# A change to a kernel

A Trainium2 kernel in raw Bass. Each change is traced through the code before it is run; then its result is given, and at the end why.

## The inputs

From the reference program:

~~~python
D_MODEL = 2048
BATCH = 1
SEQ = 256
DEPTH = 1
HEAD_DIM = 128
SB_HEADS = 8
DSA_HEADS = 8
IDX_HEADS = 16
IDX_DIM = 64
TOPK_MAX = 256
D_FF = 5632
CONV_WIDTH = 3
Q_BLOCK = 128
ROPE_THETA = 10000.0
NORM_EPS = 1e-6
N_MOD = 6
SB_WIDTH = SB_HEADS * HEAD_DIM
DSA_WIDTH = DSA_HEADS * HEAD_DIM
IDX_Q_WIDTH = IDX_HEADS * IDX_DIM
IN_SPLIT_SIZES = (SB_WIDTH, SB_WIDTH, SB_WIDTH, DSA_WIDTH, DSA_WIDTH, DSA_WIDTH,
                  IDX_Q_WIDTH, IDX_DIM, IDX_HEADS, D_MODEL, D_MODEL)
IN_WIDTH = 3 * SB_WIDTH + 3 * DSA_WIDTH + IDX_Q_WIDTH + IDX_DIM + IDX_HEADS + 2 * D_MODEL
N_META = 16
CONV_W = D_MODEL // 2
N_CONV_GROUPS = 16
CONV_K = 3
RWKV_W = D_MODEL // 2
HEAD_N = 64
N_RWKV_HEADS = RWKV_W // HEAD_N
DECAY_LORA = 96
AAA_LORA = 96
GATE_LORA = 256
FFN_K = 3
RMS_EPS = 1e-6
GN_EPS = 64e-5
DECAY_SCALE = math.exp(-0.5)
CONV_COLS = 3 * CONV_W
RWKV_COLS = 3 * RWKV_W + DECAY_LORA + AAA_LORA + GATE_LORA
IN_COLS = CONV_COLS + RWKV_COLS
def setup_inputs(seed=0):
    out = dict(first_inputs(seed))
    for name, value in second_inputs(seed + 1).items():
        if name != "x":
            out[name + "_2"] = value
    return out
def setup_inputs(seed=0):
    import zlib
    import numpy as np
    out = dict(_drawn_inputs(seed))
    spreads = {}
    factors = {'conv_b': 4.674,
     'w_decay_up_2': 8.0,
     'a_up_2': 3.4,
     'k_k_2': 8.0,
     'ln_x_w_2': 2.995,
     'ln_x_b_2': 7.735}
    for name, (base, spread) in spreads.items():
        noise = np.random.default_rng([zlib.crc32(name.encode()), seed]).standard_normal(out[name].shape)
        drawn = base * np.exp(spread * noise) if base else spread * noise
        out[name] = jnp.asarray(drawn.astype(out[name].dtype))
    for name, factor in factors.items():
        out[name] = (out[name] * factor).astype(out[name].dtype)
    return out
~~~

## The kernel

This version passes the check below. Parts that the changes do not touch are left out, as marked.

~~~python
import math
from contextlib import ExitStack
import numpy as np
import concourse.bass as bass
from concourse import mybir
F32 = mybir.dt.float32
F32R = mybir.dt.float32r
I32 = mybir.dt.int32
ACT = mybir.ActivationFunctionType
ALU = mybir.AluOpType
AX = mybir.AxisListType.X
P = 128
# ... lines 13 to 15 left out
T = 256
META = 16
# ... lines 18 to 25 left out
KH = KD // 2
# ... lines 27 to 36 left out
MIX_AT = META - HALO
CONV_AT = MIX_AT - HALO
NMIX = NT - MIX_AT
# ... lines 40 to 46 left out
BIG = 1e30
C = 64
NG = 5
MID = C // 2
# ... lines 51 to 73 left out
CONSTS = [("ident", P), ("tri", P), ("heads", P), ("past", 384), ("seen", 384), ("invf", 2), ("sign", 2), ("pick", 30),
          ("causal", P), ("first", C), ("first_turned", C), ("halves", C)] + [(f"level{b}", C) for b in LEVELS]
# ... lines 76 to 84 left out
CROSSED = ("up", "rkv", "up2")
# ... lines 86 to 92 left out
    at, where = 0, {}
# ... lines 94 to 98 left out
    count, before = [0] * NSLOT, {}
    for name, iters, units, slots, dmas in STREAM:
        before[name] = list(count)
# ... lines 102 to 105 left out
    count, before = 0, {}
    for name, iters, units, _, _ in STREAM:
        before[name] = count
# ... lines 109 to 114 left out
class Steps:
# ... lines 116 to 132 left out
    def mark(self, ins):
        self.n += 1
        ins.then_inc(self.sem, 1)
    def wait(self):
        self.eng.wait_ge(self.sem, self.base + self.i * self.per + self.n)
    def __call__(self, ins):
        self.mark(ins)
# ... lines 140 to 152 left out
def build(nc, A, out):
    before, unit0 = landed_before(), units_before()
    with ExitStack() as ctx:
# ... lines 156 to 164 left out
        bank = ctx.enter_context(nc.psum_tensor("bank", [P, 8, 512], F32))
# ... lines 166 to 216 left out
        def const(name):
            lo, hi = cw[name]
            return consts[:, lo:hi]
# ... lines 220 to 283 left out
        nm_ready, w1_done, w1_ready, tt_done, tt_ready, g_done, g_ready, tok_done, tok_ready = (
            sem(n) for n in ("nm_ready", "w1_done", "w1_ready", "tt_done", "tt_ready", "g_done", "g_ready", "tok_done", "tok_ready"))
        xl_done, xl_ready, um_done, um_ready, q_done, q_ready, r2_done, r2_ready, s_half, s_sum, hop_done, h_ready, y_done, y_read = (
            sem(n) for n in ("xl_done", "xl_ready", "um_done", "um_ready", "q_done", "q_ready", "r2_done", "r2_ready", "s_half",
                             "s_sum", "hop_done", "h_ready", "y_done", "y_read"))
# ... lines 289 to 303 left out
        def round_half(phase, u, i, h, n=SLOT):
# ... lines 305 to 308 left out
            nc.scalar.activation(half_of(whi, u, h, n), ring[:, u % PLAN[phase][3], h * n // 2:(h + 1) * n // 2], ACT.Copy)\
# ... lines 310 to 341 left out
        def round_x(phase, u, i, srcs):
# ... lines 343 to 347 left out
            for src in srcs:
                n = src.shape[-1]
                last = nc.scalar.activation(xhi[:, u % 2, at:at + n], src, ACT.Copy)
# ... lines 351 to 395 left out
        past, seen = const("past"), const("seen")
# ... lines 397 to 416 left out
        tiles = work[:, 0:7 * KW * NT].rearrange("p (k t) -> p k t", k=7 * KW)
        R_AT, K_AT, V_AT, A_AT = KW, 2 * KW, 3 * KW, 6 * KW
        B_AT = 5 * KW
        NL0, NL1, KL0, KL1, XA, tB, tK, tV, G0, G1, TT0, TT1 = carve(
            (8, P), (8, P), (8, P), (8, P), (8, P), (512,), (512,), (512,), (8, C), (8, C), (8, C), (8, C), of=mats)
        NLs, KLs, Gs, TTs = (NL0, NL1), (KL0, KL1), (G0, G1), (TT0, TT1)
        W1, NM0, NM1, UM, QT, R2, yM, H1, Ep, rkr, Hg = carve(
            (8, C), (8, C), (8, C), (8, P), (2, 4, C), (2, 4, C), (8, C), (KW, C), (2, T), (2, NT),
            (NG - 2, 2, C), of=spare)
        raM, bM, kM, vM = carve((8, 2, C), (8, C), (8, C), (8, C), of=ring[:, 0:2, :].rearrange("p a n -> p (a n)"))
        NMs = (NM0, NM1)
        NL_meta, TT_meta, G_meta = carve((8, P), (8, C), (8, C), of=ring[:, 2, :])
        NM_meta, = carve((8, C), of=ring[:, 3, :])
        def NL(g):
            return NLs[g % 2] if g else NL_meta
        def TT(g):
            return TTs[g % 2] if g else TT_meta
        def GG(g):
            return Gs[g % 2] if g else G_meta
        def NM(n):
            return NMs[n % 2] if n else NM_meta
        mixT, tok_squares = tiles[:, 2 * KW:4 * KW, :], tiles[:, 4 * KW:6 * KW, :]
        first_inverse = tiles[:, 4 * KW, 0:T]
        spare_const = consts[:, cw["past"][0]:cw["seen"][1]]
        per_token, per_token2 = spare_const[:, 0:NT], spare_const[:, NT:2 * NT]
        zt = bs
        halves_of_p = [slice(0, C), slice(C, P)]
        def combos(g):
            if g == 0:
# ... lines 446 to 451 stand in the diff
            return l if g == 0 else META_LEVELS - 1 + (len(LEVELS) - 1) * (g - 1) + l
        def hop_at(g, n):
            return 1 + (NG - 2) * (g - 1) + n
        def levels(g):
            return META_LEVELS if g == 0 else len(LEVELS)
        def bonus_bank(g, p):
            return 5 + 2 * p if g == 1 else 3 + p
        def pairs_of(at, g):
            return slice(at + 2 * (g - 1), at + 2 * g)
        def by_slot(x, s):
            return x.rearrange("p a (b s t) -> p a b s t", b=2, s=2)[:, :, :, s, :]
        def of_head(m, h):
            return m.rearrange("p (q h) t -> p q h t", h=2)[:, :, h, :]
        def pick_heads(j):
            return const("pick")[:, 14 - 2 * j:14 - 2 * j + RH]
        def all8(x):
            return x.rearrange("p a t -> p (a t)")
# ... lines 469 to 477 left out
        def _(sp):
# ... lines 479 to 573 left out
            free[0] = free[1] = (tok_done, 4)
# ... lines 575 to 598 left out
        def square_tiles(n, ks, src, ready=None):
# ... lines 600 to 626 left out
        def hand_act(n, shift=None, before_last=None):
            m = handed["act"]
            handed["act"] += 1
            for k in range(KD):
# ... lines 631 to 633 left out
                if shift is None:
                    ins = nc.scalar.activation(hhi[:, k, 0:n], hT[:, k, 0:n], ACT.Copy)
                else:
                    ins = nc.scalar.activation(hhi[:, k, 0:n], hT[:, k, 0:n], ACT.Identity, bias=shift[:, k:k + 1])
                ins.then_inc(h_hi, 1)
# ... lines 639 to 649 left out
        def _(pe):
# ... lines 651 to 673 left out
            def halves(quarter, k=KH):
                return range(quarter % 2 * (k // 2), (quarter % 2 + 1) * (k // 2))
            def project(phase, n, i, token_major, dst, between=None):
                for quarter in range(4):
# ... lines 678 to 682 left out
                    for t in range(2):
                        tt = slice(t * P, (t + 1) * P)
                        for k in halves(quarter):
                            kk_ = half * KH + k
                            to, start, stop = bank[:, dst, t * T:(t + 1) * T], kk_ == 0 and t == 0, half == 1 and k == KH - 1
# ... lines 688 to 691 left out
                            last = threefold(to, a, b, start, stop)
# ... lines 693 to 707 left out
            def sb_sums(i):
                for e in range(2):
                    pe.wait_ge(sp_done, i * 2 + (e - 1))
                    sp_ = s_e[:, e, :]
                    nc.tensor.matmul(bank[:, 6 + e, 0:T], const("tri"), sp_[:, 0:T], start=True, stop=False)
                    nc.tensor.matmul(bank[:, 6 + e, P:T], ones[:], sp_[:, T:384], start=False, stop=True)
                    nc.tensor.matmul(bank[:, 6 + e, T:384], const("tri"), sp_[:, T:384], start=True, stop=True)\
# ... lines 715 to 760 left out
            for s in range(4):
                pe.wait_ge(*qi_free[s])
                for quarter in range(4):
# ... lines 764 to 766 left out
                    for t in range(2):
                        for k in halves(quarter):
# ... lines 769 to 775 left out
                if s == 0:
                    sb_values(4)
                    pe.wait_ge(wi_copied, 1)
                    for t in range(2):
                        last = nc.tensor.transpose(bank[:, 4, t * IDX_HEADS:(t + 1) * IDX_HEADS], head_weights[:, t * P:(t + 1) * P],
                                                   const("ident")[0:IDX_HEADS, 0:IDX_HEADS])
# ... lines 782 to 790 left out
            def dsa_turns(i):
                for e in range(2):
                    pe.wait_ge(probs_done, i * 2 + (e - 1))
                    for n in range(3):
                        last = nc.tensor.transpose(bank[:, 6 + e, n * P:(n + 1) * P], s_c[:, e, n * P:(n + 1) * P],
                                                   const("ident"))
# ... lines 797 to 822 left out
            def merge(i):
# ... lines 824 to 827 left out
                for quarter in range(4):
# ... lines 829 to 831 left out
                    for t in range(2):
                        for k in halves(quarter):
# ... lines 834 to 841 left out
                for s, b in enumerate((OUT_A, OUT_B)):
# ... lines 843 to 845 left out
                    for h in range(2):
# ... lines 847 to 850 left out
                        for t in range(2):
                            for k in halves(h):
# ... lines 853 to 857 left out
            def quarter_of_pair(phase, s, u, quarter, i, rhs, width, free, wide=False):
# ... lines 859 to 872 left out
                if by_tile:
                    for k in halves(quarter):
# ... lines 875 to 877 left out
                else:
                    for t in range(2):
                        if quarter == 0 and t:
                            free(2 * s + 1)
                        for k in halves(quarter):
# ... lines 883 to 921 left out
            def turn_res(quarter):
# ... lines 923 to 926 left out
                for b in range(2):
                    for n in range(4):
                        t, f = quarter // 2, 4 * (quarter % 2 * 2 + b) + n
                        last = nc.tensor.transpose(bank[:, 6 + b, n * P:(n + 1) * P], x1[:, f, t * P:(t + 1) * P], const("ident"))
# ... lines 931 to 986 left out
            def beside_conv2(k):
# ... lines 988 to 1005 left out
                if 24 <= k < 24 + KW:
# ... lines 1007 to 1012 left out
                    for e in range(2):
                        last = nc.tensor.matmul(bank[e * RN:(e + 1) * RN, 6 + j % 2, 0:NT],
                                                const("ident")[0:RH, 2 * j + e:2 * j + e + 1].to_broadcast([RH, RN]), per_head,
# ... lines 1016 to 1026 left out
            rows = halves_of_p
            def mm(out_ap, a, b, start=True, stop=True):
                return nc.tensor.matmul(out_ap, a, b, start=start, stop=stop, skip_group_check=True)
            def stationary(src, pad, i, e, a, g):
                return pad[rows[e], i, :] if g == 0 else tiles[rows[e], src + i, a:a + C]
            def both(i, e, a, g):
                if g == 0:
                    return raM[rows[e], i, :, :].rearrange("p a t -> p (a t)")
                return tiles[rows[e], R_AT + i:A_AT + i + 1:A_AT - R_AT, a:a + C]
            def gram_nb(g, b0=3):
                for j, i, c, e, s, a in combos(g):
                    o = bank[rows[s], b0 + j % 2, j // 2 * P:(j // 2 + 1) * P]
                    if g:
                        o = o.rearrange("p (a t) -> p a t", a=2)
                    last = mm(o, stationary(B_AT, bM, i, e, a, g), both(i, e, a, g))
                last.then_inc(nb_done, 1)
            def gram_kb(g, b0=3):
                for j, i, c, e, s, a in combos(g):
                    o = bank[rows[s], b0 + j % 2, j // 2 * P:(j // 2 + 1) * P]
                    if g:
                        o = o.rearrange("p (a t) -> p a t", a=2)
                    last = mm(o, stationary(K_AT, kM, i, e, a, g), both(i, e, a, g))
                last.then_inc(kb_done, 1)
            def gram_nt(g, b0):
# ... lines 1051 to 1088 stand in the diff
            def r2(g):
                for j, i, c, e, s, a in combos(g):
                    last = mm(bank[rows[e], 3 + s, head_cols(j // 2)], UM[rows[s], j, C:P], NL(g)[rows[s], j, 0:C])
                last.then_inc(r2_done, 1)
            def outer(g, j, i, c, e, s, start):
                p = i if g == 0 else 2 * c + j // 4
                o = bank[rows[e], 5, head_cols(p)]
                mm(o, tK[rows[s], head_cols(j)], tV[rows[s], head_cols(j)], start=start, stop=False)
                return mm(o, tB[rows[s], head_cols(j)], UM[rows[s], j, 0:C], start=False)
            def own(g, j, e, s, start):
                o = bank[rows[e], 6 + (s if g else 0), head_cols(j // 2 if g else j)]
                mm(o, tV[rows[s], head_cols(j)], KLs[g % 2][rows[s], j, 0:C], start=start, stop=False)
                return mm(o, UM[rows[s], j, 0:C], NL(g)[rows[s], j, 0:C], start=False)
            def sums(g):
                pe.wait_ge(um_ready, 2 * g + 2)
                if g == 0:
                    for j, i, c, e, s, a in combos(g):
                        last = outer(g, j, i, c, e, s, j == 0)
                    last.then_inc(s_sum, 1)
                    for j, i, c, e, s, a in combos(g):
# ... lines 1109 to 1112 left out
                for half in range(2):
                    if half:
                        pe.wait_ge(s_half, g)
                    at = [x for x in combos(g) if x[4] == half and x[2] < NG - 2]
                    rest = [x for x in combos(g) if x[4] != half]
# ... lines 1118 to 1123 left out
            def state(g, c, i, e):
                return H1[rows[e], i, :] if c == 0 else Hg[rows[e], c - 1, i % 2, :]
            def hop(g, n):
# ... lines 1127 to 1132 left out
                for j, i, c, e, s, a in combos(g):
                    if c == n:
                        last = mm(bank[rows[e], 5, head_cols(2 * c + j // 4)], QT[rows[e], s, j // 2, :], state(g, c, i, e), start=False)
                last.then_inc(hop_done, 1)
            def carried(g):
                pe.wait_ge(r2_ready, g)
                pe.wait_ge(h_ready, hop_at(g, NG - 2))
                for j, i, c, e, s, a in combos(g):
                    last = mm(bank[rows[e], 6 + s, head_cols(j // 2)], state(g, c, i, e), R2[rows[e], s, j // 2, :], start=False)
                last.then_inc(y_done, 1)
            def bonus(g):
                if g > 1:
                    pe.wait_ge(tt_set, g + 1)
                    pe.wait_ge(tok_ready, 4 * g)
                for p in range(2):
                    last = nc.tensor.matmul(bank[:, bonus_bank(g, p), 0:NT], const("heads"), rkr[:, p, :], start=True, stop=True)
                last.then_inc(bonus_done, 1)
            def widen(g, l):
                n = level_at(g, l)
                pe.wait_ge(nm_ready, n + 1)
                if l == 0:
                    pe.wait_ge(tt_set, g + 1)
# ... lines 1155 to 1161 stand in the diff
                pe.wait_ge(w1_ready, n + 1)
                if l == 0:
                    pe.wait_ge(g_set, g + 1)
                else:
# ... lines 1166 to 1188 stand in the diff
                        pe.wait_ge((b_copied, c_copied, x_read)[q // 2], i * 2 + (q % 2 - 1))
                    elif q < 4:
                        pe.wait_ge(evac["lora"], q + 1)
                    else:
                        pe.wait_ge(evac["rkv"], 2 * KW + q + 1)
                for s in range(3):
                    pair_of_tiles("conv2", s, i, hx[:, :, :, CONV_AT:NT], NCONV, conv_bank, between=lambda quarter: beside_conv2(12 * i + 4 * s + quarter))
            phase_end(pe, 15, meet=False)
            widen(0, 0)
            pe.wait_ge(kb_ready, 1)
            deepen(0, 0)
            pe.wait_ge(x_read, KW)
            to_tokens(0, 5, B_AT, bM)
            pe.wait_ge(nb_ready, 1)
            to_tokens(0, 6, K_AT, kM)
            widen(0, 1)
            pe.wait_ge(exps_done, 1)
            to_tokens(0, 7, V_AT, vM)
            pe.wait_ge(tok_ready, 1)
            to_tokens(0, 5, A_AT, raM[:, :, 1, :])
# ... lines 1209 to 1215 left out
            pe.wait_ge(tok_ready, 4)
# ... lines 1217 to 1219 left out
            def after(g):
                if g == NG - 1:
                    pe.wait_ge(tok_ready, 4 * g + 4)
# ... lines 1223 to 1225 left out
            for g in range(1, NG):
# ... lines 1227 to 1238 left out
                widen(g, 2)
                sums(h)
                deepen(g, 2)
                if h:
                    pe.wait_ge(r2_ready, h)
                if more:
                    pe.wait_ge(feat_done, n + 1)
                    gram_nb(n)
                if h:
                    hop(h, 0)
                widen(g, 3)
                if more:
                    pe.wait_ge(nb_ready, n + 1)
                    gram_kb(n)
                deepen(g, 3)
                if h:
                    hop(h, 1)
                if more:
# ... lines 1257 to 1269 stand in the diff
                    bonus(n)
            gup = ring[:, 3, 0:2 * W].rearrange("p (k n) -> p k n", k=2)
            def gates(js):
                for j in js:
                    if j >= 3:
                        pe.wait_ge(centred, j - 2)
                    products(bank[:, j % 3, 0:NMIX], [(gup[:, k, j * P:(j + 1) * P], gd[:, k, MIX_AT:NT]) for k in range(2)])\
                        .then_inc(gate_tiles, 1)
            def means(js, at=0):
                for j in js:
                    pe.wait_ge(gate_copied, j + 1)
                    nc.tensor.matmul(bank[:, at + j % 3, 0:NMIX], const("heads"), y_tail[:, j, :], start=True, stop=True)\
                        .then_inc(mean_raw, 1)
            h = NG - 1
            after(h)
            um(h)
            pe.wait_ge(lora_landed, 48)
            gates(range(3))
            qt(h)
            r2(h)
            pe.wait_ge(y_read, NG - 1)
# ... lines 1291 to 1306 left out
            for j in range(KW):
                for e in range(2):
                    last = nc.tensor.matmul(bank[e * RN:(e + 1) * RN, j, 0:NMIX],
                                            const("ident")[0:RH, 2 * j + e:2 * j + e + 1].to_broadcast([RH, RN]), y_heads,
# ... lines 1311 to 1348 left out
        def _(act):
# ... lines 1350 to 1366 left out
            for k in range(KD):
                if k:
                    round_unit("ga", k, 0)
                if k == 2:
                    act.wait_ge(c_ready, 1)
                    for n in range(2):
                        nc.scalar.activation(c_chunk[n], c_all[:, n * LATE:(n + 1) * LATE], ACT.Copy).then_inc(c_ready, 1)
# ... lines 1374 to 1395 left out
            def attended(i, o_sem, yT):
                act.wait_ge(o_sem, i * 2)
                nc.scalar.activation(tile(yT, i * 2 - 2), bank[:, 3, 0:T], ACT.Copy)
                nc.scalar.activation(tile(yT, i * 2 - 1), bank[:, 3, T:2 * T], ACT.Copy).then_inc(o_read, 1)
# ... lines 1400 to 1409 left out
            def sb(i, last):
# ... lines 1411 to 1417 left out
                nc.scalar.activation(qT[:].rearrange("p a t -> p (a t)"), bank[:, 0, :], ACT.Copy).then_inc(q_read, 1)
# ... lines 1419 to 1426 left out
                nc.scalar.activation(kT[:].rearrange("p a t -> p (a t)"), bank[:, 1, :], ACT.Copy).then_inc(k_read, 1)
# ... lines 1428 to 1436 left out
                nc.scalar.activation(vS[:].rearrange("p a t -> p (a t)"), bank[:, 2, :], ACT.Copy).then_inc(v_read, 1)
# ... lines 1438 to 1464 left out
            def dsa_turned(i):
                for e in range(2):
                    act.wait_ge(turned, i * 2 + (e - 1))
                    nc.scalar.activation(s_f[:, e, :], bank[:, 6 + e, 0:384], ACT.Copy).then_inc(turned_read, 1)
# ... lines 1469 to 1472 left out
            def dsa(i, last):
# ... lines 1474 to 1484 left out
                if not first(i):
                    multiplied(act, "dsa", 5, i)
                    act.wait_ge(o2_done, i * 2)
                    nc.scalar.activation(vS[:].rearrange("p a t -> p (a t)"), bank[:, 2, :], ACT.Copy).then_inc(v2_read, 1)
                    attended(i, o2_done, ybT)
                if last:
                    nc.scalar.activation(yas[:, :, 0, :], yaT, ACT.Copy).then_inc(y_hi, 1)
            rotated(act, 4, dsa)
            def merge(i, last):
# ... lines 1494 to 1502 left out
                if first(i):
# ... lines 1504 to 1508 left out
                    nc.scalar.activation(ybs[:, 0:KW // 2, 0, :], ybT[:, 0:KW // 2, :], ACT.Copy).then_inc(y_hi, 1)
                round_unit("merge", 3, i)
                if first(i):
                    attended(4, o2_done, ybT)
                    act.wait_ge(o_read, 8)
                    nc.scalar.activation(ybs[:, KW // 2:KW, 0, :], ybT[:, KW // 2:KW, :], ACT.Copy).then_inc(y_hi, 1)
# ... lines 1515 to 1552 left out
            def linear_act(phase, read, roots=None, then=None):
                _, count, per, _, _ = PLAN[phase]
                def body(i, last):
                    crossed = phase in CROSSED and first(i)
                    if crossed:
# ... lines 1558 to 1564 left out
                    for s in range(2 if crossed else 0, per // 2):
                        if s == 2 and first(i) and phase == "up2":
                            for quarter in range(4):
                                act.wait_ge(res_turned, 2 * quarter + 1)
                                take_turned(quarter, 0, lambda to, src: nc.scalar.activation(to, src, ACT.Copy)).then_inc(turned_back, 1)
# ... lines 1570 to 1582 left out
            def up(s, i):
# ... lines 1584 to 1586 left out
                for t in range(2):
                    q = 2 * s + t
                    nc.scalar.activation(cv[:, q, 0:T], bank[:, q, T:2 * T], ACT.Copy).then_inc(rest_copied, 1)
# ... lines 1590 to 1603 left out
            nc.scalar.activation(hhi[:, :, 0:META], hT[:, :, 0:META], ACT.Copy).then_inc(h_meta, 1)
            by_rows_act("down", lambda u, i: [tile(actT, i * 4 + u)], (acted, KF))
            phase_end(act, 10, meet=False)
            def hand_raw(ready, src, dst, g, then=None):
                for f in range(KD):
                    act.wait_ge(tile_done, ready + f + 1)
                    nc.scalar.activation(dst(hhi, f), src(f), ACT.Copy, scale=g[:, f:f + 1]).then_inc(h_hi, 1)
# ... lines 1611 to 1630 left out
            def rkv(s, i):
                for t in range(2):
# ... lines 1633 to 1636 left out
                    nc.scalar.activation(tile(zr, f), zt[:, t, :], ACT.Copy, scale=m).then_inc(own_done, 1)
# ... lines 1638 to 1642 left out
            def lora(s, i):
                for t, (dst, src, m) in enumerate(lora_parts[2 * s:2 * s + 2]):
                    act.wait_ge(z_ready, 3 * KW + 2 * s + t + 1)
                    nc.scalar.activation(dst, src, ACT.Copy, scale=m).then_inc(own_done, 1)
            linear_act("lora", lora)
            phase_end(act, 14, meet=False)
            def beside_conv2(k):
# ... lines 1650 to 1668 left out
                    nc.scalar.activation(lw[:, :, 0:META], lw[:, :, 0:META], ACT.Exp)
                    nc.scalar.activation(ecm, mids, ACT.Exp)
                if k == 45:
                    act.wait_ge(zeroed, 3)
                    nc.scalar.activation(vM[:, :, 0:META], tiles[:, V_AT:V_AT + KW, 0:META], ACT.Copy).then_inc(exps_done, 1)
            for k in range(48):
                i, s, quarter = k // 12, k // 4 % 3, k % 4
                if k < 44:
                    round_half("conv2", (k // 2 + 2) % 6, (k // 2 + 2) // 6, k % 2)
                beside_conv2(k)
            phase_end(act, 15, meet=False)
            def exps(g):
                if g > 1:
                    act.wait_ge(feat_done, g)
                two = slice(2 * (g - 1), 2 * g)
                nc.scalar.activation(Ep, cums[:, two, META:NT], ACT.Exp)
                nc.scalar.activation(cums[:, two, META:NT], cums[:, two, META:NT], ACT.Exp, scale=-1.0)
                nc.scalar.activation(lw[:, two, META:NT], lw[:, two, META:NT], ACT.Exp).then_inc(exps_done, 1)
# ... lines 1687 to 1704 stand in the diff
                    nc.scalar.activation(UM[:, :, 0:C], bank[:, 4, :].rearrange("p (j t) -> p j t", j=8), ACT.Copy).then_inc(um_ready, 2)
# ... lines 1706 to 1712 stand in the diff
                if g == 0:
                    nc.scalar.activation(yM[:, :, 0:META], bank[:, 6, :].rearrange("p (j t) -> p j t", j=8)[:, :, 0:META], ACT.Copy)\
                        .then_inc(y_read, 1)
                    return
                for s in range(2):
                    ins = nc.scalar.activation(by_slot(tiles[:, pairs_of(R_AT, g), META:NT], s),
                                               bank[:, 6 + s, 0:T].rearrange("p (a b t) -> p a b t", a=2, b=2), ACT.Copy)
                ins.then_inc(y_read, 1)
            all_read(act, "conv2")
            copy_w1(0, 0)
            exps(1)
            copy_tokens(0, 0)
            copy_tokens(0, 1)
            copy_w1(0, 1)
            copy_tokens(0, 2)
            copy_tokens(0, 3)
            copy_w1(0, 2)
            for g in range(1, NG):
# ... lines 1731 to 1743 left out
                if not more:
                    act.wait_ge(bonus_ready, NG - 1)
                    nc.scalar.activation(tiles[:, R_AT:R_AT + KW, 0:META], yM[:, :, 0:META], ACT.Copy)
# ... lines 1747 to 1750 left out
            def copy_gates(js):
                for j in js:
                    act.wait_ge(gate_tiles, j + 1)
                    nc.scalar.activation(y_gate[:, j, :], bank[:, j % 3, 0:NMIX], ACT.Copy).then_inc(gate_copied, 1)
# ... lines 1755 to 1804 left out
            def up2(s, i):
                if s == 0 and not first(i):
                    act.wait_ge(evac["up2"], i * 8)
                if s % 2 == 0:
                    for t in range(2):
                        act.wait_ge(gate_scaled, i * 4 + (s + t + 1))
                        nc.scalar.activation(cv[:, 2 * s + t, 0:T], cv[:, 2 * s + t + 2, HALO:T + HALO], ACT.Copy,
                                             scale=pcol("conv_ffn", 4 * i + (s + t + 2 * KF))).then_inc(tap_done, 1)
                else:
                    multiplied(act, "up2", last_unit("up2", s, i), i)
                    for t in range(2):
                        nc.scalar.activation(us[:, 2 * s + t, :], bank[:, 2 * s + t, T:2 * T], ACT.Copy).then_inc(rest_copied, 1)
# ... lines 1817 to 1824 left out
            for b in range(8):
# ... lines 1826 to 1828 left out
                if b % 4 == 3:
                    act.wait_ge(f_squared, b + 1)
                    step(nc.scalar.activation(f_squares[:, 0, 0:4], f_sums[:, 4 * t:4 * t + 4], ACT.Copy, accum_out=f_means[:, t:t + 1]))
# ... lines 1832 to 1835 left out
        def _(dve):
# ... lines 1837 to 1844 left out
            def turn(n):
# ... lines 1846 to 1851 left out
                step(nc.vector.tensor_scalar(angles[:, 0, :], posf, const("invf")[:, f:f + 1], None, ALU.mult))
# ... lines 1853 to 1899 left out
            def late_sum(before, j, c, cs, at, ring_=late_ring):
                n = j % NSLOT
                dve.wait_ge(late_landed[n], before * (16 // NSLOT) + 16 * (j // NSLOT + 1))
                to = late_sums[:, c, at:at + 1] if isinstance(at, int) else late_sums[:, c, bass.ds(at, 1)]
                nc.vector.scalar_tensor_tensor(ring_[:, n, :], ring_[:, n, :], 1.0, cs, ALU.mult, ALU.mult,
                                               accum_out=to).then_inc(late_used, 1)
# ... lines 1906 to 1971 left out
            step(nc.vector.tensor_scalar(tabs128[:, 0, 0:T], tabs128[:, 0, 0:T], const("sign")[:, 0:1], None, ALU.mult))
            step.mark(nc.vector.tensor_scalar(tabs64[:, 0, :], tabs64[:, 0, :], const("sign")[:, 1:2], None, ALU.mult))
# ... lines 1974 to 2187 left out
            def linear_dve(phase, read, inverses=None, then=None, beside=None):
                _, count, per, _, _ = PLAN[phase]
                def body(i, last):
                    step.begin(i)
                    crossed = phase in CROSSED and first(i)
                    if crossed:
# ... lines 2194 to 2202 left out
                    for s in range(2 if crossed else 0, per // 2):
# ... lines 2204 to 2352 left out
            def beside_conv2(k):
# ... lines 2354 to 2375 left out
                elif k == 20:
                    step.wait()
                    step.mark(nc.vector.tensor_copy(mids[:, :, 0], cums[:, :, META_MID]))
                    step(nc.vector.tensor_copy(mids[:, :, 1:NG], cums[:, :, META + MID:NT:C]))
# ... lines 2380 to 2382 left out
                elif 21 <= k < 23:
                    for i in range(4 * (k - 21), 4 * (k - 21) + 4):
                        c = cums[:, i, META:NT].rearrange("p (c t) -> p c t", c=NG - 1)
                        step.mark(nc.vector.tensor_tensor(c, c, mids[:, i, 1:NG].unsqueeze(2).to_broadcast([P, NG - 1, C]), ALU.subtract))
# ... lines 2387 to 2405 left out
            def over(x, n):
                return x.unsqueeze(1).to_broadcast([P, n, x.shape[-1]])
# ... lines 2408 to 2429 left out
            def features_meta():
                m = slice(0, META)
                dve.wait_ge(zeroed, 3)
                nc.vector.scalar_tensor_tensor(raM[:, :, 1, m], lw[:, :, m], -1.0, kk[:, :, m], ALU.mult, ALU.mult)
                nc.vector.tensor_tensor(bM[:, :, m], aa[:, :, m], cums[:, :, m], ALU.mult)
                nc.vector.tensor_tensor(raM[:, :, 0, m], Ep0, zr[:, 0:KW, m], ALU.mult)
                nc.vector.tensor_tensor(decay[:, :, 0], Ep0[:, :, META - 1], ecm[:, :, 1], ALU.mult)
                nc.vector.tensor_tensor(kM[:, :, m], zr[:, KW:2 * KW, m], cums[:, :, m], ALU.mult).then_inc(feat_done, 1)
# ... lines 2438 to 2457 left out
            def features(g):
                for p in range(2):
                    i = 2 * (g - 1) + p
                    ins = nc.vector.scalar_tensor_tensor(rkr[:, p, :], zr[:, i, :], param("r_k", i), zr[:, KW + i, :], ALU.mult, ALU.mult)
                step(ins)
                dve.wait_ge(exps_done, g + 1)
                m, two = slice(META, NT), slice(2 * (g - 1), 2 * g)
                nc.vector.scalar_tensor_tensor(kk[:, two, m], lw[:, two, m], -1.0, kk[:, two, m], ALU.mult, ALU.mult)
                nc.vector.tensor_tensor(zr[:, two, m], Ep, zr[:, two, m], ALU.mult)
            def features_rest(g):
                m, two = slice(META, NT), slice(2 * (g - 1), 2 * g)
                nc.vector.tensor_tensor(decay[:, two, 1:NG - 1], Ep[:, :, C - 1:T - 1:C], ecm[:, two, 2:NG], ALU.mult)
                nc.vector.tensor_tensor(tiles[:, pairs_of(K_AT, g), m], tiles[:, pairs_of(K_AT, g), m], cums[:, two, m], ALU.mult)
                nc.vector.tensor_tensor(aa[:, two, m], aa[:, two, m], cums[:, two, m], ALU.mult).then_inc(feat_done, 1)
            def masked(dst, b0, name, width):
                for h in range(2):
                    b = bank[:, b0 + h, 0:4 * width].rearrange("p (q t) -> p q t", q=4)
                    ins = nc.vector.scalar_tensor_tensor(of_head(dst, h), b, BIG, over(const(name), 4), ALU.min, ALU.mult)
                return ins
            def take_nb(g, b0=3):
                dve.wait_ge(nb_done, g + 1)
                masked(NL(g), b0, "causal", P).then_inc(nb_ready, 1)
            def take_kb(g, b0=3):
                dve.wait_ge(kb_done, g + 1)
# ... lines 2482 to 2497 stand in the diff
                t = GG(g).rearrange("p a t -> p (a t)")
                nc.vector.tensor_tensor(t, t, bank[:, 2, :], ALU.add).then_inc(g_ready, 1)
            def take_qt(g):
                dve.wait_ge(q_done, g)
                for s in range(2):
                    ins = nc.vector.tensor_tensor(QT[:, s, :, :], bank[:, 6 + s, 0:T].rearrange("p (q t) -> p q t", q=4),
                                                  over(const("halves"), 4), ALU.add)
                ins.then_inc(q_ready, 1)
            def take_r2(g):
                dve.wait_ge(r2_done, g)
                for s in range(2):
                    ins = nc.vector.tensor_tensor(R2[:, s, :, :].rearrange("p (a b) t -> p a b t", a=2),
                                                  bank[:, 3 + s, 0:T].rearrange("p (a b t) -> p a b t", a=2, b=2),
                                                  by_slot(tiles[:, pairs_of(R_AT, g), META:NT], s), ALU.add)
                ins.then_inc(r2_ready, 1)
            def take_first():
                dve.wait_ge(s_sum, 1)
                nc.vector.tensor_tensor(H1, bank[:, 5, :].rearrange("p (i v) -> p i v", i=KW),
                                        decay[:, :, 0:1].to_broadcast([P, KW, C]), ALU.mult).then_inc(h_ready, 1)
            def take_hop(g, n):
                dve.wait_ge(hop_done, (NG - 2) * (g - 1) + n + 1)
                nc.vector.tensor_tensor(Hg[:, n, :, :], bank[:, 5, n * P:(n + 1) * P].rearrange("p (a v) -> p a v", a=2),
                                        decay[:, 2 * (g - 1):2 * g, n + 1:n + 2].to_broadcast([P, 2, C]), ALU.mult).then_inc(h_ready, 1)
            def take_bonus(g):
                dve.wait_ge(bonus_done, g)
                for p in range(2):
                    i = 2 * (g - 1) + p
                    ins = nc.vector.tensor_tensor(lw[:, i, :], zr[:, 2 * KW + i, :], bank[:, bonus_bank(g, p), 0:NT], ALU.mult)
                ins.then_inc(bonus_ready, 1)
            dve.wait_ge(lo_done, twice("conv2", 5, 3) + 2)
            take_nb(0, 6)
            take_nt(0, 0)
            begin_g(0)
            phase_end(dve, 15, meet=False)
            all_read(dve, "conv2")
            take_kb(0, 2)
            conv_hidden(3)
            features(1)
            add_turned(0, 0)
            add_g(0, 0)
            features_rest(1)
            conv_taps(3)
            add_turned(0, 1)
            add_g(0, 1)
# ... lines 2542 to 2549 stand in the diff
                more = n < NG
                add_turned(g, 0)
                add_g(g, 0)
                if more:
                    features(n)
                if h:
                    take_qt(h)
                add_turned(g, 1)
                add_g(g, 1)
                if h:
                    take_r2(h)
                if more:
                    features_rest(n)
                add_turned(g, 2)
                add_g(g, 2)
                if h == 0:
                    take_first()
# ... lines 2567 to 2576 left out
                if more:
                    take_nt(n, 3)
# ... lines 2579 to 2589 left out
            def gate_y(js):
                for n in range(js.start, js.stop + 1):
                    if n < js.stop:
                        dve.wait_ge(kk_scaled, KW + n + 1)
                        step.wait()
                        ins = nc.vector.scalar_tensor_tensor(y_tail[:, n, :], y_tail[:, n, :], param("ln_b", n), lw[:, n, MIX_AT:NT],
# ... lines 2596 to 2601 left out
                    if n < js.stop:
                        step.mark(ins)
# ... lines 2604 to 2655 left out
            def add_mixed(at):
                if at < KD:
                    ins = nc.vector.scalar_tensor_tensor(mixT[:, at, MIX_AT:NT], mixT[:, at, MIX_AT:NT], param("g_post_mix", at), rms[:, 0:NMIX],
# ... lines 2659 to 2663 left out
                if at < KD:
                    step.mark(ins)
# ... lines 2666 to 2738 left out
        def _(pool):
# ... lines 2740 to 2762 left out
            nc.gpsimd.memset(reset[:, META:NT:C], 0.0).then_inc(zeroed, 1)
            pool.wait_ge(lo_done, twice("conv2", 3, 3) + 2)
            nc.gpsimd.memset(raM, 0.0)
            nc.gpsimd.memset(bM, 0.0)
            nc.gpsimd.memset(kM, 0.0).then_inc(zeroed, 1)
            pool.wait_ge(lo_done, twice("conv2", 4, 3) + 2)
            nc.gpsimd.memset(vM, 0.0).then_inc(zeroed, 1)
            for g in range(NG):
                for l in range(levels(g)):
# ... lines 2772 to 2779 left out
                    nc.gpsimd.tensor_tensor(NM(n), NL(g)[:, :, C:P],
                                            const(f"level{LEVELS[l]}").unsqueeze(1).to_broadcast([P, 8, C]), ALU.mult).then_inc(nm_ready, 1)
def constant_block():
# ... lines 2783 to 2789 left out
    put("ident", (p == j).astype(np.float32))
# ... lines 2791 to 2799 left out
        at = np.arange(P) % d
# ... lines 2801 to 2805 left out
    s, t = p % C, np.arange(C)[None, :]
# ... lines 2807 to 2810 left out
    put("first_turned", level(1, t, s))
    put("halves", (s == t).astype(np.float32))
# ... lines 2813 to 2857 left out
~~~

## The check

Each version is built for the chip and then run in the instruction-level simulator with its race detector on. The run must end, and the outputs must be finite and agree with the reference within bounds. A version can fail by a data race, a semaphore race, a deadlock, NaN or inf, wrong values, a read of memory that it has not written, or a refusal by the build. The simulator fills memory that was never written with NaN and refuses most reads of bytes that still belong to an earlier tile. The race detector takes semaphore waits and drains, with what follows from them, as order. Queue order serves between TensorE's matmuls and transposes, except in the row-tile case below; on another engine it does not order a compute instruction's write after an earlier compute instruction's read, whatever the distance. It also counts as data races, when nothing orders them, two engines on one PSUM bank and 32-partition quadrant, reads included; two matmuls from different row tiles of one tiling mode into one bank and quadrant; and two Pool instructions in which different Q7 cores both read or both write the same 16 partitions, the cores being counted from each operand's start partition. A wait on an engine's compute instruction covers its earlier compute instructions. Most reads of SBUF or PSUM bytes last written under another tensor's name are refused, padding included.

## Change 1, to the kernel above

~~~diff
--- before.py
+++ after.py
@@ -446,6 +446,12 @@
                 return [(i, i, None, e, e, 0) for i in range(KW) for e in range(2)]
             return [(4 * p + 2 * b + e, 2 * (g - 1) + p, 2 * b + s, e, s, META + P * b + C * s)
                     for p in range(2) for b in range(2) for s in range(2) for e in range(2)]
+        def crossed(g, e, s):
+            return s if g == 0 else s ^ e
+        def in_banks(b0, at):
+            return bank[:, b0:b0 + 2, at * C:(at + 4) * C].rearrange("p h (q t) -> p h q t", q=4)
+        def by_head(m):
+            return m.rearrange("p (q h) t -> p h q t", h=2)
         def level_at(g, l):
             return l if g == 0 else META_LEVELS + len(LEVELS) * (g - 1) + l
         def turn_at(g, l):
@@ -1051,38 +1057,42 @@
                 for j, i, c, e, s, a in combos(g):
                     last = mm(bank[rows[s], b0 + j % 2, j // 2 * C:(j // 2 + 1) * C], stationary(A_AT, raM[:, :, 1, :], i, e, a, g),
                               stationary(B_AT, bM, i, e, a, g))
+                    if g and e:
+                        last = mm(bank[rows[crossed(g, e, s)], b0 + 1, (4 + j // 2) * C:(5 + j // 2) * C], stationary(B_AT, bM, i, e, a, g),
+                                  stationary(A_AT, raM[:, :, 1, :], i, e, a, g))
                 last.then_inc(nt_done, 1)
-            def to_tokens(g, b, src, pad):
+            def shared(r, b0, at, g, j, e):
                 if g == 0:
-                    for j, i, c, e, s, a in combos(g):
-                        last = mm(bank[rows[e], b, i * C:(i + 1) * C], pad[rows[e], i, :], const("halves")[rows[e], :])
-                else:
-                    for q in range(4):
-                        a = META + q % 2 * P
-                        last = nc.tensor.transpose(bank[:, b, q * P:(q + 1) * P], tiles[:, src + 2 * (g - 1) + q // 2, a:a + P],
-                                                   const("ident"))
+                    return bank[rows[r], b0, head_cols(j)]
+                return bank[rows[r], b0 + e, (at + j // 2) * C:(at + j // 2 + 1) * C]
+            def to_tokens(g, b, src, pad, at=0, across=False):
+                for j, i, c, e, s, a in combos(g):
+                    last = mm(shared(crossed(g, e, s) if across else s, b, at, g, j, e), stationary(src, pad, i, e, a, g),
+                              const("halves")[rows[e], :])
                 last.then_inc(tok_done, 1)
             def head_cols(j):
                 return slice(j * C, (j + 1) * C)
             def xl(g):
                 for j, i, c, e, s, a in combos(g):
-                    last = mm(bank[rows[s], 3, head_cols(j)], KLs[g % 2][rows[s], j, C:P], tV[rows[s], head_cols(j)])
+                    last = mm(shared(crossed(g, e, s), 3, 0, g, j, e), KLs[g % 2][rows[s], j, C:P], tV[rows[s], head_cols(j)])
                 last.then_inc(xl_done, 1)
             def um(g):
                 pe.wait_ge(xl_ready, g + 1)
                 pe.wait_ge(g_ready, level_at(g, levels(g) - 1) + 1)
+                if g:
+                    pe.wait_ge(y_read, g)
                 for j, i, c, e, s, a in combos(g):
-                    G = GG(g)[rows[s], j, :]
+                    at = rows[crossed(g, e, s)]
+                    G = GG(g)[at, j, :]
                     if g == 0:
-                        last = mm(bank[rows[s], 4, head_cols(j)], G, XA[rows[s], j, 0:C])
+                        last = mm(bank[rows[s], 4, head_cols(j)], G, XA[at, j, 0:C])
                     else:
-                        last = mm(bank[rows[s], 4 + j // 4, j % 4 * P:(j % 4 + 1) * P], G, XA[rows[s], j, :])
+                        last = mm(bank[rows[s], (4, 6)[j // 4] + e, j // 2 % 2 * P:(j // 2 % 2 + 1) * P], G, XA[at, j, :])
                     if g and j == 3 and e == 1 and s == 1:
                         last.then_inc(um_done, 1)
                 last.then_inc(um_done, 2 if g == 0 else 1)
             def qt(g):
                 pe.wait_ge(um_ready, 2 * g + 2)
-                pe.wait_ge(y_read, g)
                 for j, i, c, e, s, a in combos(g):
                     last = mm(bank[rows[e], 6 + s, head_cols(j // 2)], UM[rows[s], j, C:P], tB[rows[s], head_cols(j)])
                 last.then_inc(q_done, 1)
@@ -1155,7 +1165,7 @@
                 else:
                     pe.wait_ge(tt_ready, turn_at(g, l - 1) + 1)
                 for j, i, c, e, s, a in combos(g):
-                    last = mm(bank[rows[s], 0, head_cols(j)], NM(n)[rows[s], j, :], TT(g)[rows[s], j, :])
+                    last = mm(shared(crossed(g, e, s), 0, 0, g, j, e), NM(n)[rows[s], j, :], TT(g)[rows[s], j, :])
                 last.then_inc(w1_done, 1)
             def deepen(g, l):
                 n = level_at(g, l)
@@ -1166,23 +1176,22 @@
                     pe.wait_ge(g_ready, n)
                 if l < levels(g) - 1:
                     for j, i, c, e, s, a in combos(g):
-                        last = mm(bank[rows[s], 1, head_cols(j)], GG(g)[rows[s], j, :], W1[rows[s], j, :])
+                        at = rows[crossed(g, e, s)]
+                        last = mm(shared(s, 1 if g == 0 else 0, 4, g, j, e), GG(g)[at, j, :], W1[at, j, :])
                     last.then_inc(tt_done, 1)
                 for j, i, c, e, s, a in combos(g):
-                    last = mm(bank[rows[s], 2, head_cols(j)], W1[rows[s], j, :], GG(g)[rows[s], j, :])
+                    at = rows[crossed(g, e, s)]
+                    last = mm(bank[at, 2, head_cols(j)], W1[at, j, :], GG(g)[at, j, :])
                 last.then_inc(g_done, 1)
-            def tokens_b(g):
+            def tokens_bk(g):
                 if g < NG - 1:
                     pe.wait_ge(tt_set, g + 2)
                 to_tokens(g, 3, B_AT, bM)
-            def tokens_k(g):
-                to_tokens(g, 4, K_AT, kM)
-            def tokens_v(g):
-                pe.wait_ge(tok_ready, 4 * g + 1)
+                to_tokens(g, 3, K_AT, kM, at=4)
+            def tokens_va(g):
+                pe.wait_ge(tok_ready, 4 * g + 2)
                 to_tokens(g, 3, V_AT, vM)
-            def tokens_a(g):
-                pe.wait_ge(tok_ready, 4 * g + 2)
-                to_tokens(g, 4, A_AT, raM[:, :, 1, :])
+                to_tokens(g, 3, A_AT, raM[:, :, 1, :], at=4, across=True)
             for i in range(4):
                 def conv_bank(q):
                     if i:
@@ -1257,13 +1266,11 @@
                     pe.wait_ge(kb_ready, n + 1)
                     gram_nt(n, 3)
                 widen(g, 4)
-                tokens_b(g)
-                tokens_k(g)
+                tokens_bk(g)
                 if h:
                     hop(h, 2)
                 deepen(g, 4)
-                tokens_v(g)
-                tokens_a(g)
+                tokens_va(g)
                 if h:
                     carried(h)
                 if more:
@@ -1687,18 +1694,24 @@
             def copy_w1(g, l):
                 n = level_at(g, l)
                 act.wait_ge(w1_done, n + 1)
-                nc.scalar.activation(W1.rearrange("p a t -> p (a t)"), bank[:, 0, :], ACT.Copy).then_inc(w1_ready, 1)
+                if g == 0:
+                    nc.scalar.activation(W1.rearrange("p a t -> p (a t)"), bank[:, 0, :], ACT.Copy).then_inc(w1_ready, 1)
+                else:
+                    nc.scalar.activation(by_head(W1), in_banks(0, 0), ACT.Copy).then_inc(w1_ready, 1)
             def copy_tokens(g, k):
-                act.wait_ge(tok_done, 4 * g + k + 1)
-                b = (5, 6, 7, 5)[k] if g == 0 else 3 + k % 2
-                if k == 3:
-                    ins = nc.scalar.activation(XA[:, :, C:P], bank[:, b, :].rearrange("p (j t) -> p j t", j=8), ACT.Copy)
+                act.wait_ge(tok_done, 4 * g + (k // 2 * 2 + 2 if g else k + 1))
+                to = XA[:, :, C:P] if k == 3 else (tB, tK, tV)[k].rearrange("p (j t) -> p j t", j=8)
+                if g == 0:
+                    ins = nc.scalar.activation(to, bank[:, (5, 6, 7, 5)[k], :].rearrange("p (j t) -> p j t", j=8), ACT.Copy)
                 else:
-                    ins = nc.scalar.activation((tB, tK, tV)[k], bank[:, b, :], ACT.Copy)
+                    ins = nc.scalar.activation(by_head(to), in_banks(3, k % 2 * 4), ACT.Copy)
                 ins.then_inc(tok_ready, 1)
             def copy_xl(g):
                 act.wait_ge(xl_done, g + 1)
-                nc.scalar.activation(XA[:, :, 0:C], bank[:, 3, :].rearrange("p (j t) -> p j t", j=8), ACT.Copy).then_inc(xl_ready, 1)
+                if g == 0:
+                    nc.scalar.activation(XA[:, :, 0:C], bank[:, 3, :].rearrange("p (j t) -> p j t", j=8), ACT.Copy).then_inc(xl_ready, 1)
+                else:
+                    nc.scalar.activation(by_head(XA[:, :, 0:C]), in_banks(3, 0), ACT.Copy).then_inc(xl_ready, 1)
             def copy_um(g):
                 if g == 0:
                     act.wait_ge(um_done, 2)
@@ -1706,7 +1719,8 @@
                     return
                 for half in range(2):
                     act.wait_ge(um_done, 2 * g + half + 1)
-                    nc.scalar.activation(UM[:, 4 * half:4 * half + 4, :], bank[:, 4 + half, :].rearrange("p (j t) -> p j t", j=4),
+                    nc.scalar.activation(by_head(UM[:, 4 * half:4 * half + 4, :]),
+                                         bank[:, 4 + 2 * half:6 + 2 * half, 0:T].rearrange("p h (q t) -> p h q t", q=2),
                                          ACT.Copy).then_inc(um_ready, 1)
             def copy_y(g):
                 act.wait_ge(y_done, g + 1)
@@ -2482,16 +2496,26 @@
                 masked(KLs[g % 2], b0, "causal", P).then_inc(kb_ready, 1)
             def take_nt(g, b0):
                 dve.wait_ge(nt_done, g + 1)
-                step(masked(TT(g), b0, "first_turned", C))
+                ins = masked(TT(g), b0, "first_turned", C)
+                if g:
+                    ins = nc.vector.scalar_tensor_tensor(of_head(GG(g), 1), bank[:, b0 + 1, 4 * C:8 * C].rearrange("p (q t) -> p q t", q=4), BIG,
+                                                         over(const("first"), 4), ALU.min, ALU.mult)
+                step(ins)
                 nc.vector.tensor_tensor(TT(g), TT(g), over(const("halves"), 8), ALU.add).then_inc(tt_set, 1)
             def begin_g(g):
                 dve.wait_ge(nb_ready, g + 1)
-                step(nc.vector.tensor_tensor(GG(g), NL(g)[:, :, C:P], over(const("first"), 8), ALU.mult))
+                if g:
+                    step(nc.vector.tensor_tensor(of_head(GG(g), 0), of_head(NL(g), 0)[:, :, C:P], over(const("first"), 4), ALU.mult))
+                else:
+                    step(nc.vector.tensor_tensor(GG(g), NL(g)[:, :, C:P], over(const("first"), 8), ALU.mult))
                 nc.vector.tensor_tensor(GG(g), GG(g), over(const("halves"), 8), ALU.add).then_inc(g_set, 1)
             def add_turned(g, l):
                 dve.wait_ge(tt_done, turn_at(g, l) + 1)
-                t = TT(g).rearrange("p a t -> p (a t)")
-                nc.vector.tensor_tensor(t, t, bank[:, 1, :], ALU.add).then_inc(tt_ready, 1)
+                if g == 0:
+                    t, u = TT(g).rearrange("p a t -> p (a t)"), bank[:, 1, :]
+                else:
+                    t, u = by_head(TT(g)), in_banks(0, 4)
+                nc.vector.tensor_tensor(t, t, u, ALU.add).then_inc(tt_ready, 1)
             def add_g(g, l):
                 n = level_at(g, l)
                 dve.wait_ge(g_done, n + 1)
@@ -2542,8 +2566,8 @@
             take_nb(1)
             take_kb(1)
             add_g(0, 2)
+            take_nt(1, 3)
             begin_g(1)
-            take_nt(1, 3)
             take_bonus(1)
             for g in range(1, NG):
                 h, n = g - 1, g + 1
~~~

### Trace

1. The hunks in order.
- Helpers `crossed`, `in_banks`, `by_head`.
- `gram_nt`: a second product for e=1, columns 4C:8C of bank b0+1.
- `to_tokens`: 64-row products through `shared` replace the 128-wide transposes.
- `xl`: banks 3 and 4 for g>0.
- `um`: banks 4,5 then 6,7; the `y_read` wait moves here from `qt`.
- `widen`/`deepen`: W1 in columns 0:256 and the TT product in 256:512 of banks 0,1.
- `tokens_bk`/`tokens_va`: two token sets share banks 3,4; waits change.
- ACT copies: `copy_w1`, `copy_tokens`, `copy_xl`, `copy_um` follow the layouts.
- DVE: `take_nt` also writes head 1 of GG, `begin_g` only head 0, `add_turned` reads banks 0,1; `take_nt(1, 3)` goes ahead of `begin_g(1)`.

2. Helpers. For g>0, j = 4p+2b+e, so j%2 = e and j//2 runs 0..3. `by_head` splits j as (q h), h=e; `in_banks(b0, at)` gives bank b0+h, columns (at+q)*64. `shared` writes bank b0+e, column (at+j//2)*64. These agree. `crossed` also names locals of other functions, which do not reach this one.

3. `gram_nt`: do two row tiles meet in one bank and quadrant? Operands start at rows[e], the first output is bank b0+e, and the added one is bank b0+1 with e=1. Bank b0+1 sees only row tile 1. The added output has B tokens on partitions and A tokens on columns, just as NL columns C:P, placed at rows[s^1]. j=1 (p=b=0, e=1), s=0 lands in rows 64..127, bank 4, columns 256:320. `take_nt` reads 4C:8C of bank b0+1 into `of_head(GG(g), 1)`, q=0. Masks repeat by `p % C`. Correct.

4. GG is written earlier, in `take_nt`. Could um(h) still read that parity? For n>2, GG(n) shares Gs[n%2] with h=n-2. On PE, gram_nt(n) follows um(h), and DVE waits `nt_done`, which covers it. The head 1 write is closed by `step(ins)` before `begin_g` adds `halves`. For g=1 the swap puts it first. For n>1, `take_nt(n, 3)` is printed, the `begin_g(n)` line is left out; no printed line puts it earlier.

5. `widen`: NM and TT at rows[s], row tile s, output bank e, rows[s^e]. In bank 1, rows r come from tile 1-r. `deepen` takes GG and W1 at rows[s^e], output rows[s] of bank e: in bank 1, rows r again come from tile 1-r, in bank 0 from tile r. No row-tile conflict. The G product goes from at to at in bank 2, tile r to rows r. W1 columns 0:256 and TT columns 256:512 do not overlap, and every product has start=True, so cleared bits harm nothing.

6. Sharing banks 0,1 between PE, ACT and DVE. `deepen` follows `w1_ready`, so ACT has finished. The next `widen` waits `tt_ready`, so DVE has finished. The last level has no TT product. widen(1,0) waits `tt_set` 2, which follows add_turned(0,1) on DVE; bank 1's meta use is thus over. The TT add has three free dimensions, as `take_r2` already has.

7. `to_tokens`, g>0: `stationary` at rows[e] times `halves` at rows[e], bank 3+e: row tile e only in each bank. Values are token by channel, j in its place. tokens_bk waits `tt_set` g+2, which take_nt(g+1) gives after all its bank reads. For g=4 no gram is there; banks 3,4 were last read by take_r2, and `r2_ready` is waited on in the loop.

8. Token counts. g=1: B,K bring `tok_done` to 6, V,A to 8. `copy_tokens` waits 4+2=6 for k=0,1 and 4+4=8 for k=2,3. tokens_va waits `tok_ready` 6, given after both copies. g=4: 18, then 20. ACT needs nothing from PE between k=2 and k=3, so no cycle. tB, tK, tV of h are read by PE in qt and sums before these products, so `tok_done` covers that reuse.

9. `xl`: KL and tV at rows[s], tile s, output bank 3+e, rows[s^e]: in bank 4 rows r from tile 1-r. Earlier tokens there came from tile e; the wait on `tok_ready` (bonus waits 4*g, the last `after` 4*g+4) separates them. For g>1 bonus uses 3,4; `take_bonus` reads both before one increment. The line of `after` that waits for it is left out, but bank 3 already depended on it.

10. `um`: G and XA at rows[s^e], output rows[s]. XA columns 0:C come crossed from `xl`, columns C:P from `across=True`, G crossed by step 3. j=5, e=1, s=0 goes to bank 7, columns 0:128, rows 0..63 from tile 1. `copy_um` half 1 reads banks 6,7, q=0, h=1 into UM j=5. j=3, e=1, s=1 is the last product of the first half, so ACT reads 4,5 while PE writes 6,7.

11. Are banks 5,6,7 free by then? The Trainium skill's PSUM page says any two engines on one bank and quadrant collide, reads included.
- Bank 5: carried(h) waits `h_ready` at hop_at(h, 3), i.e. 4 for h=1, after all hops are taken. For um(1), take_first precedes add_g(1,4) on DVE, whose `g_ready` um awaits.
- Banks 6,7: `y_read` ≥ g; copy_y(g-1) has read both for g>1, and bank 6 for g=1. Bonus(1) in bank 7 was read by take_bonus(1), ahead of the same `g_ready`.
- Bank 4: `xl_ready`.

12. Could the moved `y_read` wait deadlock? It would if ACT placed copy_y(g-1) after copy_um(g). The loop lines of ACT are left out. PE issues carried(g-1) before um(g), and the tail copy of yM stands after copy_y(0). No printed line shows the bad order. qt(g) still follows um(g), so its lost wait is covered.

13. Tail: gates write banks 0..2 after um(4), which awaited the last `g_ready`; ACT and DVE have finished there. r2 uses banks 3,4 after `um_ready` 10. Closed.

14. Weighing: the riskiest new access is um into banks 6,7, closed by `pe.wait_ge(y_read, g)`; next the early GG write, closed by `nt_done`. What remains is the hidden order of ACT's copy_y and DVE's begin_g. The forecast is a pass.

Verdict before the run: it passes the check (chance of passing: 77 in 100).

### Result

The version passed the check. It also gave the right result on a Trainium2 chip.

## Why change 1 passed

A near version failed with a data race:

~~~text
PsumBankConflict: PSUM bank conflict (core 0): Activation READ(bank) and the earlier PE WRITE(bank) both use PSUM bank 3, partitions 0-31, and nothing orders them: the earlier instruction is PE instruction #14229 and engine Activation is only synchronized with PE instructions through #14216.
Prior Instruction I-8941 :  PE Matmult out=[dt.float32@bank_set+1984:[[4096, 64], [1, 64]]] in=[dt.float32@consts_61_set+1442:[[1826, 64], [1, 64]], dt.float32@work_79_set+4768:[[18432, 64], [1, 64]]] start_tensor_calc=True stop_tensor_calc=True tile_size=(64, 64) tile_position=(0, 0) 
[cut]
~~~

From that version to this one (the hunks that bear on the fault; 5 others are left out):

~~~diff
--- before.py
+++ after.py
@@ -1183,15 +1184,12 @@
                     last = mm(bank[at, 2, head_cols(j)], W1[at, j, :], GG(g)[at, j, :])
                 last.then_inc(g_done, 1)
-            def tokens_b(g):
+            def tokens_bk(g):
                 if g < NG - 1:
                     pe.wait_ge(tt_set, g + 2)
                 to_tokens(g, 3, B_AT, bM)
-            def tokens_k(g):
                 to_tokens(g, 3, K_AT, kM, at=4)
-            def tokens_v(g):
-                pe.wait_ge(tok_ready, 4 * g + 1)
+            def tokens_va(g):
+                pe.wait_ge(tok_ready, 4 * g + 2)
                 to_tokens(g, 3, V_AT, vM)
-            def tokens_a(g):
-                pe.wait_ge(tok_ready, 4 * g + 2)
                 to_tokens(g, 3, A_AT, raM[:, :, 1, :], at=4, across=True)
             for i in range(4):
@@ -1704,5 +1700,5 @@
                     nc.scalar.activation(by_head(W1), in_banks(0, 0), ACT.Copy).then_inc(w1_ready, 1)
             def copy_tokens(g, k):
-                act.wait_ge(tok_done, 4 * g + k + 1)
+                act.wait_ge(tok_done, 4 * g + (k // 2 * 2 + 2 if g else k + 1))
                 to = XA[:, :, C:P] if k == 3 else (tB, tK, tV)[k].rearrange("p (j t) -> p j t", j=8)
                 if g == 0:
~~~

The easiest place to break is the sharing of banks 3 and 4 by two token sets. With `at=4`, K goes into columns 256:512 of the banks that hold B in columns 0:256. The rule comes from the check and from the Trainium skill's PSUM page: two engines may not be on one bank and 32-partition quadrant at once, whatever the columns.

What holds it is the count in `copy_tokens`, `(k // 2 * 2 + 2 if g else k + 1)`. For g=1, ACT waits for 6 before it copies B or K, and 8 before V or A. `tokens_va` waits for `tok_ready` 6, so PE rewrites after both copies.

The near version waited for `4 * g + k + 1`, that is 5, B alone. Its message names a PE write at bank offset 1984, which is 3*512 + 448, the block 7*64: `at=4` with j//2=3. The two ids lie 13 apart, and j=6, s=0, e=0 is the 13th of the 16 products. Its `work` operand starts at 4768 = 17*272 + 144, that is tile `K_AT + 1` at token 144, so the write is K's for g=1. The ACT read is not named by tile, but its order ends at #14216, the instruction just before K's first product, which is where a wait for 5 ends: it is the copy of B. `tokens_v` also waited only for `4 * g + 1`, one copy.

Before the change B and K had separate banks, 3 and 4.

The trace in hindsight. The forecast was right. Step 8 decided it: counts 6 and 8 on `tok_done`, and 6 on `tok_ready`, recount correctly, though the step does not say that the shared bank is what makes them necessary. Step 14 ranked another access as riskiest.



Steps 4, 9 and 12 rest partly on left-out lines: the place of `begin_g` for n>1, the wait on `take_bonus` in `after`, and the order of `copy_y` before `copy_um` on ACT. The pass settles these for the simulator, and the right result on the chip agrees.

To carry over. When a change packs two results that had separate PSUM banks into one bank, check that the reader of the first waits for the last matmul into that bank, or that the second result's matmuls wait for that reader, and that the next writer waits for every copy out of it; separate columns do not help.
